# A change to a kernel

A Trainium2 kernel in raw Bass. Each change is traced through the code before it is run; then its result is given, and at the end why.

## The inputs

From the reference program:

~~~python
D_MODEL = 1024
BATCH = 1
SEQ = 256
DEPTH = 1
DEC_BATCH = 1
DEC_SEQ = 64
PAST_LEN = 128
CHUNK = 64
LEFT_CHUNKS = 8
ATT_WINDOW = LEFT_CHUNKS * CHUNK
BAND = ATT_WINDOW + CHUNK
N_HEADS = 16
HEAD_DIM = 64
D_ATT = N_HEADS * HEAD_DIM
MAX_REL = 128
N_REL = 2 * MAX_REL + 1
D_CONV = D_MODEL
CONV_WIDTH = 31
N_EXPERTS = 32
TOP_K = 4
D_EXPERT = D_MODEL
SWIGLU_LIMIT = 7.0
SWIGLU_ALPHA = 1.702
MOE_BLOCK = 128
LN_EPS = 1e-5
NEG_INF = -1e30
DN_ALPHA = (2 * DEPTH) ** 0.25
DN_BETA = (8 * DEPTH) ** -0.25
C_IN = 3 * D_ATT + 2 * D_CONV + 2 * D_MODEL
SPLITS = (D_ATT, 2 * D_ATT, 3 * D_ATT, 3 * D_ATT + D_CONV, 3 * D_ATT + 2 * D_CONV,
          3 * D_ATT + 2 * D_CONV + D_MODEL)
kernel_name = 'streaming_band_attn_conformer_conv_moe'
~~~

The reference program's inputs, by name, type and shape:

~~~text
x_prompt: float32 [1, 256, 1024]
x_sample: float32 [1, 64, 1024]
cache_k: float32 [1, 1, 128, 16, 64]
cache_v: float32 [1, 1, 128, 16, 64]
state_conv: float32 [1, 1, 30, 1024]
w_in: float32 [1, 1024, 7168]
b_in: float32 [1, 7168]
rel_bias: float32 [1, 16, 257]
w_att_o: float32 [1, 1024, 1024]
w_dw: float32 [1, 31, 1024]
b_dw: float32 [1, 1024]
conv_ln_g: float32 [1, 1024]
conv_ln_b: float32 [1, 1024]
w_pw: float32 [1, 1024, 1024]
w_out: float32 [1, 1024, 1024]
b_out: float32 [1, 1024]
ln1_g: float32 [1, 1024]
ln1_b: float32 [1, 1024]
w_router: float32 [1, 1024, 32]
b_router: float32 [1, 32]
w_gate: float32 [1, 32, 1024, 1024]
b_gate: float32 [1, 32, 1024]
w_up: float32 [1, 32, 1024, 1024]
b_up: float32 [1, 32, 1024]
w_down: float32 [1, 32, 1024, 1024]
b_down: float32 [1, 32, 1024]
ln2_g: float32 [1, 1024]
ln2_b: float32 [1, 1024]
~~~

## The kernel

This version passes the check below. Parts that the changes do not touch are left out, as marked.

~~~python
from contextlib import ExitStack
import concourse.bass as bass
from concourse import mybir
ALU = mybir.AluOpType
ACT = mybir.ActivationFunctionType
AXX = mybir.AxisListType.X
F32 = mybir.dt.float32
BF16 = mybir.dt.bfloat16
F16 = mybir.dt.float16
I32 = mybir.dt.int32
U32 = mybir.dt.uint32
P = 128
D = 1024
KC = D // P
NP_, NS_ = 256, 64
T = NP_ + NS_
TT = [(0, 128), (128, 128), (256, 64)]
H, HD = 16, 64
# ... lines 19 to 25 left out
E = 32
TOPK = 4
SLOTS = 32
Q = P // SLOTS
MAXB = T // SLOTS
MAXREL = 128
NREL = 2 * MAXREL + 1
REV = 384
ALPHA = 2.0 ** 0.25
# ... lines 35 to 39 left out
def encoder_step(nc, x_prompt, x_sample, cache_k, cache_v, state_conv, w_in, b_in, rel_bias, w_att_o,
# ... lines 41 to 43 left out
    rev_dram = nc.dram_tensor("rev_bias", [H, REV], F32, kind="Internal").ap()
    def rows(ap):
# ... lines 46 to 57 left out
    with ctx:
        WB = KC * D
        S0 = 6 * WB
        SB = ctx.enter_context(nc.sbuf_tensor("SB", [P, S0 + 7902], F32))
        PS = ctx.enter_context(nc.psum_tensor("PS", [P, 8, 512], F32))
        def view(off, *dims, rows=P):
            n = 1
            for d in dims:
                n *= d
            ap = SB[0:rows, off:off + n]
            if len(dims) == 2:
                ap = ap.rearrange("p (a b) -> p a b", a=dims[0])
            if len(dims) == 3:
                ap = ap.rearrange("p (a b c) -> p a b c", a=dims[0], b=dims[1])
            return ap
# ... lines 73 to 83 left out
        WG, WU, WD = (wbuf[2], wbuf[0]), (wbuf[1], wbuf[5]), (wbuf[4], wbuf[3])
        ring = [view(s * 4096, KC, 512) for s in range(2)]
# ... lines 86 to 99 left out
        xtok = view(3 * WB, 3, D)
# ... lines 101 to 103 left out
        x1T = view(3 * WB + 3072, KC, T)
# ... lines 105 to 109 left out
        mixT = xT
# ... lines 111 to 122 left out
        ln1g_bc, ln1b_bc = (view(S0 + 2560 + i * 1024, D) for i in range(2))
        xs = view(S0, 2560)
        yacc = view(S0 + 2560, 2560)
        M0 = S0 + 5120
# ... lines 127 to 133 left out
        ident = view(M0 + 1856, P)
        iota = view(M0 + 1984, E)
        gates = view(M0 + 2016, 3, E)
        rank = view(M0 + 2112, 3, E)
        rankT = view16(M0 + 2208, F16, T, rows=E)
# ... lines 139 to 144 stand in the diff
        slotno = view(M0 + 2778, 1)
        slotcol = view(M0 + 2466, MAXB)
        slotbase = view(M0 + 2476, MAXB)
        eps_c = view(M0 + 2486, 1)
        gcol = view(M0 + 2487, 3)
        onehot = view(M0 + 2490, E)
        wr = view(M0 + 512, KC, E)
        br_bc = view(M0 + 256, E)
        sm = M0 + 1024
        stats = view(sm, 3, 12)
        mv = view(sm + 36, 3, 2)
        rstd = view(sm + 42, 3)
# ... lines 157 to 160 left out
        R0 = S0 + 2560
        lg = view(R0, 3, E)
        top8 = view(R0 + 96, 3, 8)
        idx8 = view(R0 + 120, 3, 8).bitcast(U32)
        idxf = view(R0 + 144, 3 * TOPK)
        e4 = view(R0 + 168, 3, 4)
        ssum = view(R0 + 180, 3)
        rs4 = view(R0 + 184, 3)
        ntop = view(R0 + 188, 3)
        term = view(R0 + 192, 3, TOPK, E)
# ... lines 171 to 179 stand in the diff
        key = view(R1, E, rows=E)
        diag = view(R1 + 32, 3, E, rows=E)
        cols = view(R1 + 128, 3, rows=E)
        above = view(R1 + 132, 1, rows=E)
        at_place = view(R1 + 136, E, rows=E)
# ... lines 185 to 187 left out
        def sem(name):
            if name not in sems:
                sems[name] = ctx.enter_context(nc.semaphore(name))
            return sems[name]
        def apart(eng):
            eng.wait_ge(sem("tables_done"), 1)
        def load_halves(eng, buf, src, name, used=None, count=None):
            step = src.shape[1] // 2
            for h in range(2):
                if used is not None:
                    eng.wait_ge(sem(used[h]), count)
                eng.dma_start(buf[:, 4 * h:4 * h + 4, :], src[:, step * h:step * h + step, :]).then_inc(sem(f"{name}_{h}"), 16)
# ... lines 200 to 203 left out
        def x_part(tt, half):
            if tt < 2:
                return xs[:, D * tt + 512 * half:D * tt + 512 * half + 512]
            return xs[64 * half:64 * half + 64, 2 * D:2 * D + 512]
        block = ctx.enter_context(nc.Block())
        @block.sync
        def _(sp):
# ... lines 211 to 244 left out
            src = bass.AP(tensor=rev_dram.tensor, offset=0, ap=[[1, P], [REV, H], [1, 2 * P]])
            sp.dma_start(relb, src).then_inc(sem("relb_in"), 16)
# ... lines 247 to 249 left out
            sp.dma_start(nvp_v, vtok[:, 0:2, :]).then_inc(sem("v_out"), 16)
            sp.dma_start(nvs_v[PAST - NS_:PAST], vtok[0:NS_, 2, :]).then_inc(sem("v_out"), 16)
# ... lines 252 to 257 left out
            sp.dma_start(ln1g_bc, ln1_g.broadcast_to([P, D])).then_inc(sem("ln1_in"), 16)
            sp.dma_start(ln1b_bc, ln1_b.broadcast_to([P, D])).then_inc(sem("ln1_in"), 16)
            sp.dma_start(wr, w_router[0].rearrange("(p c) n -> p c n", p=P)).then_inc(sem("wr_in"), 16)
            sp.dma_start(br_bc, b_router.broadcast_to([P, E])).then_inc(sem("wr_in"), 16)
            for s in range(2):
                group(s, w_out_v[:, :, s, :], "ao_mm", 4 * (s + 1))
            sp.wait_ge(sem("ktok_ready"), 6)
            sp.dma_start(nkp_v, ktok[:, 0:2, :]).then_inc(sem("k_out"), 16)
            sp.dma_start(nks_v[PAST - NS_:PAST], ktok[0:NS_, 2, :]).then_inc(sem("k_out"), 16)
            sp.wait_ge(sem("ktok_mm"), 6)
# ... lines 268 to 279 stand in the diff
                for par in range(2):
                    used = sp.value_load(tbl[0:1, bass.ds(q * 2 + (par - 1), 1)], min_val=1, max_val=200)
                    e = sp.value_load(order[0:1, bass.ds(q * 2 + par, 1)], min_val=0, max_val=E - 1)
                    load_halves(sp, WG[par], weights(wg_v, e), f"wg{par}", ["gate_half", "gate_done"], used)
                    load_halves(sp, WU[par], weights(wu_v, e), f"wu{par}", ["up_half", "up_done"], used)
                    load_halves(sp, WD[par], weights(wd_v, e), f"wd{par}", ["down_half", "down_done"], used)
            used = sp.value_load(tbl[0:1, E - 1:E], min_val=1, max_val=200)
            sp.wait_ge(sem("gate_done"), used)
            sp.dma_start(WG[0][:, 0, :], ln2_g.broadcast_to([P, D])).then_inc(sem("ln2_in"), 16)
            sp.dma_start(WG[0][:, 1, :], ln2_b.broadcast_to([P, D])).then_inc(sem("ln2_in"), 16)
            for tt in range(2):
                sp.wait_ge(sem("y_ready"), tt + 1)
                sp.dma_start(y_prompt[0, P * tt:P * tt + P, :], WG[0][:, 2 + tt, :]).then_inc(sem("y_out"), 16)
            sp.wait_ge(sem("y_ready"), 3)
            sp.dma_start(y_sample[0], WG[0][0:NS_, 4, :]).then_inc(sem("y_out"), 16)
# ... lines 295 to 298 left out
        def _(pool):
            n = [0]
            def link(ins):
                n[0] += 1
                ins.then_inc(sem("pool_chain"), 1)
                pool.wait_ge(sem("pool_chain"), n[0])
            pool.sem_inc(sem("proj_evac"), 4)
            pool.sem_inc(sem("yadd"), 3)
            for name in ("gsig", "h_ready", "y_sb", "hT_ready", "bc_mm", "gath_mm"):
                pool.sem_inc(sem(name), 1)
            link(pool.memset(ident, 0.0))
            pool.affine_select(ident, ident, pattern=[[-1, P]], compare_op=ALU.not_equal, fill=1.0,
                               base=0, channel_multiplier=1).then_inc(sem("ident_ready"), 1)
            pool.memset(mean_w, 1.0 / D).then_inc(sem("consts"), 1)
            pool.memset(eps_c, EPS).then_inc(sem("consts"), 1)
# ... lines 314 to 325 left out
            for g in range(Q):
                s = slice(32 * g, 32 * g + 32)
                pool.tensor_copy(onehot[s, :], ident[s, s]).then_inc(sem("onehot_ready"), 1)
# ... lines 329 to 331 left out
            for tt, (_, r) in enumerate(TT):
                link(pool.tensor_scalar(xtok[0:r, tt, :], xtok[0:r, tt, :], ALPHA, None, ALU.mult))
                pool.tensor_tensor(xtok[0:r, tt, :], xtok[0:r, tt, :], bout_bc[0:r], ALU.add).then_inc(sem("xr_ready"), 1)
                pool.wait_ge(sem("xr_ready"), tt + 1)
# ... lines 336 to 341 left out
            for part in range(2):
                link(pool.tensor_copy(bias_lo, raw_lo))
                link(pool.tensor_tensor(raw_lo, raw_lo, bias_lo, ALU.subtract))
            pool.tensor_copy(bias_lo, raw_lo).then_inc(sem("bias_ready"), 1)
            pool.wait_ge(sem("bias_ready"), 1)
            link(pool.memset(tri, 1.0))
            pool.affine_select(tri, tri, pattern=[[1, P]], compare_op=ALU.is_ge, fill=0.0,
# ... lines 349 to 354 stand in the diff
                blocks = pool.value_load(nblk[0:1, bass.ds(k, 1)], min_val=1, max_val=MAXB)
                e = pool.value_load(order[0:1, bass.ds(k, 1)], min_val=0, max_val=E - 1)
                with pool.Fori(0, blocks) as b:
                    i = first + b
                    pool.wait_ge(sem("gath_mm"), i + 1)
                    pool.wait_ge(sem("tables_done"), 1)
                    pool.tensor_tensor(sel, rank[:, :, bass.ds(e, 1)].broadcast_to([P, 3, SLOTS]),
                                       iota.rearrange("p (a s) -> p a s", a=1).broadcast_to([P, 3, SLOTS]),
                                       ALU.subtract).then_inc(sem("sel_diff"), 1)
                    pool.wait_ge(sem("sel_diff"), i + 1)
                    pool.wait_ge(sem("tables_done"), 1)
                    pool.tensor_tensor(sel, sel, slotbase[:, bass.ds(b, 1)].rearrange("p (a s) -> p a s", a=1).broadcast_to([P, 3, SLOTS]),
                                       ALU.subtract).then_inc(sem("sel_off"), 1)
                    pool.wait_ge(sem("tables_done"), 1)
                    pool.wait_ge(sem("sel_off"), i + 1)
                    pool.tensor_scalar(sel, sel, 0.0, None, ALU.is_equal).then_inc(sem("sel_ready"), 1)
                    pool.wait_ge(sem("bc_mm"), i + 1)
                    pool.wait_ge(sem("tables_done"), 1)
                    pool.tensor_copy(hot[:, 0:1], onehot[:, bass.ds(e, 1)]).then_inc(sem("hot_ready"), 1)
                    pool.tensor_copy(hot16[:, 0:1], onehot[0:E, bass.ds(e, 1)]).then_inc(sem("hot_ready"), 1)
            total = pool.value_load(tbl[0:1, E:E + 1], min_val=1, max_val=200)
            pool.wait_ge(sem("gath_mm"), total + 1)
            pool.tensor_tensor(sel, sel, sel, ALU.subtract).then_inc(sem("sel_ready"), 1)
        @block.scalar
        def _(act):
            act.dma_start(par_rows[0:56, :], b_in.rearrange("a (c p) -> (a c) p", p=P)).then_inc(sem("par_in"), 16)
            act.dma_start(par_rows[56:64, :], b_dw.rearrange("a (c p) -> (a c) p", p=P)).then_inc(sem("par_in"), 16)
            act.dma_start(par_rows[64:72, :], conv_ln_g.rearrange("a (c p) -> (a c) p", p=P)).then_inc(sem("par_in"), 16)
# ... lines 383 to 387 left out
            def tile(i, s, t, dst, func, col):
                act.wait_ge(sem("proj_mm"), i * 8 + (s * 4 + t + 1))
                c = s * 4 + t
                act.activation(dst[:, bass.ds(c, 1), :].rearrange("p a n -> p (a n)"), PS[:, t, 0:T], func,
                               bias=parT[:, bass.ds(col + c, 1)]).then_inc(sem("proj_evac"), 1)
# ... lines 393 to 404 left out
            for b in range(4):
                act.wait_ge(sem("convout_mm"), b + 1)
                if b == 0:
                    act.wait_ge(sem("xr_ready"), 3)
# ... lines 409 to 428 left out
            for c in range(KC):
                act.activation(zc[:, c, :], zc[:, c, :], ACT.Silu, bias=parT[:, 72 + c:73 + c],
                               scale=parT[:, 64 + c:65 + c]).then_inc(sem("z_ready"), 1)
# ... lines 432 to 440 left out
            def evac_p(j):
# ... lines 442 to 447 left out
                act.copy(pt[0:64, 896:1024], PS[0:64, 4, 384:512]).then_inc(sem("pT_ready"), 1)
            def evac_o(j):
                act.wait_ge(sem("o_mm"), j + 1)
                act.copy(oT[:, j, :], PS[:, 5, 0:T]).then_inc(sem("o_ready"), 1)
# ... lines 452 to 457 left out
            for b in range(6):
                tt, half = b // 2, b % 2
                r = TT[tt][1]
                act.wait_ge(sem("ktok_mm"), b + 1)
                act.copy(ktok[0:r, tt, half * 512:half * 512 + 512], PS[0:r, 4 + b % 4, :]).then_inc(sem("ktok_ready"), 1)
            def std1(tt):
# ... lines 464 to 483 stand in the diff
                act.copy(xg, PS[:, 3, 256:512].rearrange("p (j q s) -> p j q s", j=2, q=Q)).then_inc(sem("xg_ready"), 1)
            act.wait_ge(sem("gath_mm"), 2)
# ... lines 486 to 502 stand in the diff
                act.wait_ge(sem("trx_mm"), i + 1)
                act.activation(tin, PS[:, 0, 0:256], ACT.Sigmoid, scale=SW_ALPHA).then_inc(sem("sig"), 1)
                act.wait_ge(sem("trh_mm"), i + 1)
                act.copy(hT, PS[:, 3, 0:256].rearrange("p (j q s) -> p j q s", j=2, q=Q)).then_inc(sem("hT_ready"), 1)
                act.wait_ge(sem("gath_mm"), i + 3)
# ... lines 508 to 511 left out
                act.copy(ysb, PS[:, 2, 256:512]).then_inc(sem("y_sb"), 1)
            for tt, (_, r) in enumerate(TT):
                if tt == 1:
                    act.wait_ge(sem("yadd"), total * 3 + 6)
# ... lines 516 to 519 left out
                act.activation(rstd[0:r, tt:tt + 1], mv[0:r, tt, 1:2], ACT.Sqrt, bias=eps_c[0:r]).then_inc(sem("std2"), 1)
                act.wait_ge(sem("shift2"), tt + 1)
                src = yacc[:, D * tt:D * tt + D] if tt < 2 else WG[0][0:64, 4, :]
                act.activation(WG[0][0:r, 2 + tt, :], src, ACT.Identity,
                               bias=shift[0:r, tt:tt + 1], scale=rstd[0:r, tt:tt + 1]).then_inc(sem("norm2"), 1)
        @block.vector
        def _(dve):
            n = [0]
            def link(ins):
                n[0] += 1
                ins.then_inc(sem("dve_chain"), 1)
                dve.wait_ge(sem("dve_chain"), n[0])
            for c in range(KC):
                dve.wait_ge(sem("xT_mm"), c + 1)
                dve.tensor_copy(xT[:, c, :], PS[:, c % 4, 0:T]).then_inc(sem("xT_ready"), 1)
# ... lines 535 to 618 left out
            for j in range(PAIRS):
                normalise(j)
                dve.wait_ge(sem("pw_mm"), j + 1)
                dve.tensor_tensor(mixT[:, j, :], PS[:, 6 + j % 2, 0:T], gb[:, j, :], ALU.mult).then_inc(sem("pw_evac"), 1)
# ... lines 623 to 626 left out
            for t in range(KC):
                dve.wait_ge(sem("ao_mm"), t + 1)
                ins = dve.tensor_tensor(ga[:, t, :], PS[:, t % 4, 0:T], ga[:, t, :], ALU.mult)
# ... lines 630 to 663 stand in the diff
            dve.tensor_copy(above_at[:, 0:E:3], iota[0:E, 0:11])
            dve.tensor_scalar(above_at[:, 2:E:3], iota[0:E, 0:10], -2.0, float(E - 3), ALU.mult, ALU.add)
# ... lines 666 to 703 stand in the diff
            link(dve.tensor_tensor(diag[:, 0, :], key, ident[0:E, 0:E], ALU.mult))
            link(dve.tensor_reduce(cols, diag, AXX, ALU.add))
            link(dve.tensor_scalar(key, key, cols[:, 0:1], None, ALU.is_gt))
            link(dve.tensor_reduce(above, key, AXX, ALU.add))
            dve.tensor_scalar(at_place, above_at, above, None, ALU.is_equal).then_inc(sem("at_place_ready"), 1)
# ... lines 709 to 725 stand in the diff
                    y = yacc[:, D * tt:D * tt + D].rearrange("p (q n) -> p q n", q=Q)
                    ps = PS[:, 4:8, 0:256]
                else:
# ... lines 729 to 735 stand in the diff
                e = dve.value_load(order[0:1, bass.ds(k, 1)], min_val=0, max_val=E - 1)
                with dve.Fori(0, blocks) as b:
                    i = first + b
                    dve.wait_ge(sem("gate_done"), i + 1)
                    dve.tensor_scalar(PS[:, 0, 0:256], PS[:, 0, 0:256], LIMIT, None, ALU.min).then_inc(sem("gmin"), 1)
                    dve.wait_ge(sem("sig"), i + 1)
                    dve.tensor_tensor(tin, tin, PS[:, 0, 0:256], ALU.mult).then_inc(sem("gsig"), 1)
# ... lines 743 to 745 left out
                    dve.wait_ge(sem("gsig"), i + 2)
                    dve.wait_ge(sem("upc"), i + 1)
                    dve.scalar_tensor_tensor(tin, PS[:, 1, 0:256], 1.0, tin, ALU.add, ALU.mult).then_inc(sem("h_ready"), 1)
# ... lines 749 to 751 left out
                    dve.wait_ge(sem("tables_done"), 1)
                    dve.tensor_copy(gcol.rearrange("p (t a) -> p t a", a=1), gates[:, :, bass.ds(e, 1)]).then_inc(sem("gcol_set"), 1)
                    dve.wait_ge(sem("bc_mm"), i + 2)
                    dve.wait_ge(sem("tables_done"), 1)
# ... lines 756 to 759 left out
            total = dve.value_load(tbl[0:1, E:E + 1], min_val=1, max_val=200)
            def var2(tt, src):
# ... lines 762 to 765 left out
                dve.bn_aggr(mv[0:r, tt, :], stats[0:r, tt, :]).then_inc(sem("var2"), 1)
# ... lines 767 to 796 left out
        def _(pe):
# ... lines 798 to 852 left out
            def values(s):
                pe.wait_ge(sem(f"ring{s}"), 16 * 7)
                for tt, (t0, r) in enumerate(TT):
                    bank = [0, 1, 2, 3, 6, 7][3 * s + tt]
# ... lines 857 to 932 left out
            for t in range(KC):
                s = t // 4
                if t % 4 == 0:
                    pe.wait_ge(sem(f"ring{s}"), 16 * 9)
# ... lines 937 to 943 left out
            for b in range(6):
                tt, half = b // 2, b % 2
                t0, r = TT[tt]
                if b >= 4:
                    pe.wait_ge(sem("ktok_ready"), b - 3)
                for c in range(4):
# ... lines 950 to 991 stand in the diff
            pe.wait_ge(sem("chosen_ready"), 1)
            def ranked(out, tt):
                m = TT[tt][1]
                for s in range(tt + 1):
                    r = TT[s][1]
                    for o in range(0, P, m):
# ... lines 998 to 1024 stand in the diff
                        r = slice(0, P) if tt < 2 else slice(64 * (q // 2), 64 * (q // 2) + 64)
                        ins = pe.matmul(PS[32 * q:32 * q + 32, 2, 0:256], sel[r, tt, :], x_part(tt, q // 2)[:, k],
                                        start=(tt == 0), stop=(tt == 2))
                ins.then_inc(sem("gath_mm"), 1)
            def turn_x(need):
                pe.wait_ge(sem("tin_x"), need)
# ... lines 1031 to 1040 stand in the diff
                    if c == KC // 2 - 1:
                        ins.then_inc(sem(half), 1)
                for q in range(Q):
                    r = slice(64 * (q // 2), 64 * (q // 2) + 64)
                    pe.matmul(PS[32 * q:32 * q + 32, bank, 0:256], hot[r, 0:1].broadcast_to([64, SLOTS]), bias_hm[r, which, q % 2, :],
                              start=False, stop=False)
                for q in range(Q):
                    r = slice(32 * q, 32 * q + 32)
                    ins = pe.matmul(PS[r, bank, 0:256], hot[r, 0:1].broadcast_to([32, SLOTS]), bias_lo[r, which, :],
                                    start=False, stop=True)
                ins.then_inc(sem(done), 1)
            def combine(i, tt):
                pe.wait_ge(sem("yadd"), i * 3 + (3 + tt))
                for q in range(Q):
                    r = slice(32 * q, 32 * q + 32)
                    if tt < 2:
                        out = PS[:, 4 + q, 0:256]
                    else:
# ... lines 1059 to 1085 stand in the diff
                            ins = tr(PS[:, 3, P * j:P * j + P], tin[:, j:256:2])
                        ins.then_inc(sem("trh_mm"), 1)
                        who = hot16[:, 0:1].broadcast_to([E, P])
                        pe.matmul(PS[:, 0, 256:512], who, rankT[:, 0:256], start=True, stop=True)
                        pe.matmul(PS[:, 1, 256:256 + NS_], who, rankT[:, 256:T], start=True, stop=True).then_inc(sem("bc_mm"), 1)
                        combine(i, 2)
                        turn_x(i + 2)
                        pe.wait_ge(sem("hT_ready"), i + 2)
                        for ck in range(KC):
                            if ck % 4 == 0:
                                pe.wait_ge(sem(f"wd{par}_{ck // 4}"), q * 16 + 16)
# ... lines 1097 to 1102 left out
            total = pe.value_load(tbl[0:1, E:E + 1], min_val=1, max_val=200)
            pe.wait_ge(sem("y_sb"), total + 1)
            pe.wait_ge(sem("scat_ready"), total + 1)
# ... lines 1106 to 1129 left out
~~~

## The check

Each version is built for the chip and then run in the instruction-level simulator with its race detector on. The run must end, and the outputs must be finite and agree with the reference within bounds. A version can fail by a data race, a semaphore race, a deadlock, NaN or inf, wrong values, a read of memory that it has not written, or a refusal by the build. The simulator fills memory that was never written with NaN and refuses most reads of bytes that still belong to an earlier tile.

## Change 1, to the kernel above

~~~diff
--- before.py
+++ after.py
@@ -139,6 +139,7 @@
         tbl = SB[E:E + 1, M0 + 2208:M0 + 2242].bitcast(I32)
         order = SB[E:E + 1, M0 + 2242:M0 + 2274].bitcast(I32)
         nblk = SB[E:E + 1, M0 + 2274:M0 + 2306].bitcast(I32)
+        tbl3 = SB[E:E + 1, M0 + 2306:M0 + 2322].bitcast(I32)
         sel = view(M0 + 2368, 3, SLOTS)
         hot = view16(M0 + 2464, BF16, 2)
         hot16 = view16(M0 + 2465, F16, 2, rows=E)
@@ -171,9 +172,11 @@
         chosen = view16(R0 + 576, BF16, 3, E)
         cnt = view(R0 + 752, E, rows=1)
         nb = view(R0 + 784, E, rows=1)
-        cum = view(R0 + 816, E, rows=1)
-        one_r = view(R0 + 848, E, rows=1)
-        above_n = view(R0 + 880, E, MAXB, rows=1)
+        sel0 = view(R0 + 2208, 3, SLOTS)
+        one_r = view(R0 + 816, E, rows=1)
+        starts = view(R0 + 848, E + 2, rows=1)
+        three = view(R0 + 1432, E // 2, rows=1)
+        above_n = view(R0 + 882, E, MAXB, rows=1)
         tri = view16(R0 + 2048, BF16, P)
         ones16 = view16(R0 + 2112, BF16, P)
         R1 = R0 + 1200
@@ -268,12 +271,12 @@
             load_halves(sp, WU[0], wu_v[0], "wu0")
             sp.wait_ge(sem("mix_ready"), KC)
             load_halves(sp, WD[0], wd_v[0], "wd0")
-            sp.wait_ge(sem("out_mm"), 6)
+            sp.wait_ge(sem("out_mm"), 3)
             load_halves(sp, WG[1], wg_v[1], "wg1")
             sp.wait_ge(sem("k_out"), 32)
             load_halves(sp, WU[1], wu_v[1], "wu1")
             sp.wait_ge(sem("v_out"), 32)
-            sp.wait_ge(sem("logit_mm"), 1)
+            sp.wait_ge(sem("logit_mm"), 2)
             load_halves(sp, WD[1], wd_v[1], "wd1")
             sp.wait_ge(sem("tables_done"), 1)
             with sp.Fori(1, E // 2) as q:
@@ -349,6 +352,10 @@
                                base=0, channel_multiplier=-1).then_inc(sem("tri_ready"), 1)
             pool.memset(ones16, 1.0).then_inc(sem("tri_ready"), 1)
             pool.wait_ge(sem("tri_ready"), 2)
+            pool.wait_ge(sem("rank_ready"), 1)
+            link(pool.tensor_tensor(sel0, rank[:, :, 0:1].broadcast_to([P, 3, SLOTS]),
+                                    iota.rearrange("p (a s) -> p a s", a=1).broadcast_to([P, 3, SLOTS]), ALU.subtract))
+            pool.tensor_scalar(sel0, sel0, 0.0, None, ALU.is_equal).then_inc(sem("sel0_ready"), 1)
             pool.wait_ge(sem("tables_done"), 1)
             with pool.Fori(0, E) as k:
                 first = pool.value_load(tbl[0:1, bass.ds(k, 1)], min_val=0, max_val=200)
@@ -464,20 +471,24 @@
                 r = TT[tt][1]
                 act.wait_ge(sem("var1"), tt + 1)
                 act.activation(rstd[0:r, tt:tt + 1], mv[0:r, tt, 1:2], ACT.Sqrt, bias=eps_c[0:r]).then_inc(sem("std1"), 1)
+            def turned_x1(tt):
+                act.wait_ge(sem("x1T_mm"), tt + 1)
+                act.copy(x1T[:, :, P * tt:P * tt + P], PS[:, 2 * tt:2 * tt + 2, :].rearrange("p b (c n) -> p (b c) n", c=4))\
+                   .then_inc(sem("x1T_a"), 1)
+            act.wait_ge(sem("xr_ready"), 3)
+            act.copy(xtok[64:128, 2, 512:D], xtok[0:64, 2, 512:D]).then_inc(sem("xr2_ready"), 1)
             std1(0)
+            act.wait_ge(sem("v_out"), 32)
+            turned_x1(0)
             std1(1)
+            turned_x1(1)
             std1(2)
-            act.wait_ge(sem("v_out"), 32)
-            for c in range(KC):
-                act.wait_ge(sem("x1T_mm"), c + 1)
-                act.copy(x1T[:, c, 0:NP_], PS[:, c, 0:NP_]).then_inc(sem("x1T_a"), 1)
-            act.wait_ge(sem("top_ready"), 1)
             for tt in range(3):
+                act.wait_ge(sem("top_ready"), 1 + tt // 2)
                 act.activation(e4[:, tt, :], top8[:, tt, 0:4], ACT.Exp, bias=ntop[:, tt:tt + 1],
                                accum_out=ssum[:, tt:tt + 1]).then_inc(sem("e4_ready"), 1)
             act.wait_ge(sem("rankT_mm"), 1)
             act.copy(rankT, PS[0:E, 5, 0:T]).then_inc(sem("rankT_ready"), 1)
-            act.wait_ge(sem("tables_done"), 1)
             def gathered():
                 act.copy(tin, PS[:, 2, 0:256]).then_inc(sem("tin_x"), 1)
             def turned():
@@ -486,17 +497,7 @@
             gathered()
             act.wait_ge(sem("trx_mm"), 1)
             turned()
-            for tt in range(3):
-                for half in range(2):
-                    if tt < 2:
-                        dst = yacc[:, D * tt:D * tt + D].rearrange("p (q c) -> p q c", c=KC)[:, :, 4 * half:4 * half + 4]
-                        src = x_part(tt, half).rearrange("p (c q) -> p q c", c=4)
-                        act.activation(dst, src, ACT.Copy, scale=ALPHA).then_inc(sem("y_init"), 1)
-            for half in range(2):
-                dst = yacc[64 * half:64 * half + 64, 2 * D:2 * D + 512].rearrange("p (q c) -> p q c", c=KC)
-                for k in range(2):
-                    src = x_part(2, k).rearrange("p (c q) -> p q c", c=4)[:, 64 * half:64 * half + 64, :]
-                    act.activation(dst[:, :, 4 * k:4 * k + 4], src, ACT.Copy, scale=ALPHA).then_inc(sem("y_init"), 1)
+            act.wait_ge(sem("tables_done"), 1)
             total = act.value_load(tbl[0:1, E:E + 1], min_val=1, max_val=200)
             with act.Fori(0, total) as i:
                 act.wait_ge(sem("gmin"), i + 1)
@@ -630,34 +631,80 @@
                 link(ins)
                 dve.tensor_tensor(mixT[:, t, :], mixT[:, t, :], ga[:, t, :], ALU.add).then_inc(sem("mix_ready"), 1)
             dve.wait_ge(sem("xr_ready"), 3)
-            for s in range(2):
-                for tt, (_, r) in enumerate(TT):
-                    dve.wait_ge(sem("out_mm"), 3 * s + tt + 1)
-                    c = slice(512 * s, 512 * s + 512)
-                    dve.tensor_tensor(xtok[0:r, tt, c], xtok[0:r, tt, c], PS[0:r, 3 * s + tt, :], ALU.add)\
-                       .then_inc(sem("x1_pre"), 1)
-                    dve.wait_ge(sem("x1_pre"), 3 * s + tt + 1)
-                    link(dve.bn_stats(stats[0:r, tt, 6 * s:6 * s + 6], xtok[0:r, tt, c]))
-                    if s == 1:
-                        dve.bn_aggr(mv[0:r, tt, :], stats[0:r, tt, :]).then_inc(sem("var1"), 1)
-                        dve.wait_ge(sem("std1"), tt + 1)
-                        link(dve.reciprocal(rstd[0:r, tt:tt + 1], rstd[0:r, tt:tt + 1]))
-                        dve.wait_ge(sem("ln1_in"), 32)
-                        v = xtok[0:r, tt, :]
-                        link(dve.tensor_scalar(v, v, mv[0:r, tt, 0:1], rstd[0:r, tt:tt + 1], ALU.subtract, ALU.mult))
-                        link(dve.tensor_tensor(v, v, ln1g_bc[0:r], ALU.mult))
-                        if tt < 2:
-                            ins = dve.tensor_tensor(xs[:, D * tt:D * tt + D].rearrange("p (c q) -> p c q", c=KC),
-                                                    v.rearrange("p (q c) -> p c q", c=KC),
-                                                    ln1b_bc.rearrange("p (q c) -> p c q", c=KC), ALU.add)
-                        else:
-                            for half in range(2):
-                                k = slice(4 * half, 4 * half + 4)
-                                ins = dve.tensor_tensor(x_part(2, half).rearrange("p (c q) -> p c q", c=4),
-                                                        v.rearrange("p (q c) -> p c q", c=KC)[:, k, :],
-                                                        ln1b_bc[0:r].rearrange("p (q c) -> p c q", c=KC)[:, k, :], ALU.add)
-                        ins.then_inc(sem("x1_ready"), 1)
+            dve.wait_ge(sem("xr2_ready"), 1)
+            def norm1(tt):
+                r = TT[tt][1]
+                v = xtok[0:r, tt, :]
+                dve.wait_ge(sem("out_mm"), tt + 1)
+                if tt < 2:
+                    w = v.rearrange("p (s n) -> p s n", s=2)
+                    dve.tensor_tensor(w, w, PS[:, 2 * tt:2 * tt + 2, :], ALU.add).then_inc(sem("x1_pre"), 1)
+                else:
+                    for s in range(2):
+                        c, k = slice(512 * s, 512 * s + 512), slice(64 * s, 64 * s + 64)
+                        ins = dve.tensor_tensor(xtok[0:r, 2, c], xtok[k, 2, c], PS[k, 4, :], ALU.add)
+                    ins.then_inc(sem("x1_pre"), 1)
+                dve.wait_ge(sem("x1_pre"), tt + 1)
+                for s in range(2):
+                    ins = dve.bn_stats(stats[0:r, tt, 6 * s:6 * s + 6], xtok[0:r, tt, 512 * s:512 * s + 512])
+                link(ins)
+                dve.bn_aggr(mv[0:r, tt, :], stats[0:r, tt, :]).then_inc(sem("var1"), 1)
+                dve.wait_ge(sem("std1"), tt + 1)
+                link(dve.reciprocal(rstd[0:r, tt:tt + 1], rstd[0:r, tt:tt + 1]))
+                dve.wait_ge(sem("ln1_in"), 32)
+                link(dve.tensor_scalar(v, v, mv[0:r, tt, 0:1], rstd[0:r, tt:tt + 1], ALU.subtract, ALU.mult))
+                link(dve.tensor_tensor(v, v, ln1g_bc[0:r], ALU.mult))
+                if tt < 2:
+                    ins = dve.tensor_tensor(xs[:, D * tt:D * tt + D].rearrange("p (c q) -> p c q", c=KC),
+                                            v.rearrange("p (q c) -> p c q", c=KC),
+                                            ln1b_bc.rearrange("p (q c) -> p c q", c=KC), ALU.add)
+                else:
+                    for half in range(2):
+                        k = slice(4 * half, 4 * half + 4)
+                        ins = dve.tensor_tensor(x_part(2, half).rearrange("p (c q) -> p c q", c=4),
+                                                v.rearrange("p (q c) -> p c q", c=KC)[:, k, :],
+                                                ln1b_bc[0:r].rearrange("p (q c) -> p c q", c=KC)[:, k, :], ALU.add)
+                ins.then_inc(sem("x1_ready"), 1)
+            for tt in range(3):
+                norm1(tt)
             dve.wait_ge(sem("x1_ready"), 3)
+            dve.wait_ge(sem("wr_in"), 32)
+            def largest(tiles, bank):
+                n = tiles.stop - tiles.start
+                link(dve.tensor_tensor(lg[:, tiles, :], PS[:, bank, 0:n * E].rearrange("p (t e) -> p t e", t=n),
+                                       br_bc.rearrange("p (a e) -> p a e", a=1).broadcast_to([P, n, E]), ALU.add))
+                for tt in range(tiles.start, tiles.stop):
+                    ins = dve.max(top8[:, tt, :], lg[:, tt, :])
+                link(ins)
+                dve.tensor_scalar(ntop[:, tiles], top8[:, tiles, 0], -1.0, None, ALU.mult).then_inc(sem("top_ready"), 1)
+            def shares(tiles):
+                n = tiles.stop - tiles.start
+                for tt in range(tiles.start, tiles.stop):
+                    ins = dve.max_index(idx8[:, tt, :], top8[:, tt, :], lg[:, tt, :])
+                link(ins)
+                at = slice(TOPK * tiles.start, TOPK * tiles.stop)
+                link(dve.tensor_copy(idxf[:, at].rearrange("p (t k) -> p t k", t=n), idx8[:, tiles, 0:TOPK]))
+                def by_expert(v):
+                    return v.rearrange("p (k a) -> p k a", a=1).broadcast_to([P, n * TOPK, E])
+                terms = term[:, tiles, :, :].rearrange("p t k e -> p (t k) e")
+                link(dve.tensor_tensor(terms, iota.rearrange("p (a e) -> p a e", a=1).broadcast_to([P, n * TOPK, E]),
+                                       by_expert(idxf[:, at]), ALU.is_equal))
+                dve.wait_ge(sem("e4_ready"), tiles.stop)
+                link(dve.reciprocal(rs4[:, tiles], ssum[:, tiles]))
+                link(dve.tensor_tensor(e4[:, tiles, :], e4[:, tiles, :],
+                                       rs4[:, tiles].rearrange("p (t a) -> p t a", a=1).broadcast_to([P, n, TOPK]), ALU.mult))
+                link(dve.tensor_tensor(terms, terms, by_expert(e4[:, tiles, :].rearrange("p t k -> p (t k)")), ALU.mult))
+                link(dve.tensor_tensor(term[:, tiles, 0:2, :], term[:, tiles, 0:2, :], term[:, tiles, 2:4, :], ALU.add))
+                link(dve.tensor_tensor(gates[:, tiles, :], term[:, tiles, 0, :], term[:, tiles, 1, :], ALU.add))
+                dve.tensor_scalar(chosen[:, tiles, :], gates[:, tiles, :], 0.0, None, ALU.is_gt).then_inc(sem("chosen_ready"), 1)
+            dve.wait_ge(sem("logit_mm"), 1)
+            largest(slice(0, 2), 5)
+            dve.wait_ge(sem("v_out"), 32)
+            dve.wait_ge(sem("x1T_mm"), 3)
+            for half in range(2):
+                ins = dve.tensor_copy(x1T[:, 4 * half:4 * half + 4, NP_:T], PS[:, 4 + 3 * half, 0:256].rearrange("p (c n) -> p c n", c=4))
+            ins.then_inc(sem("x1T_d"), 1)
+            shares(slice(0, 2))
             link(dve.tensor_copy(tie, iota[0:E, 0:E]))
             link(dve.memset(tie[:, 0:1], -1e6))
             link(dve.memset(tie[:, 1:2], 1e6))
@@ -666,38 +713,16 @@
             link(dve.tensor_scalar(above_at[:, 1:E:3], iota[0:E, 0:11], -2.0, float(E - 2), ALU.mult, ALU.add))
             link(dve.memset(above_at[:, 1:2], float(E - 1)))
             link(dve.memset(above_at[:, E - 1:E], float(E - 2)))
-            dve.wait_ge(sem("v_out"), 32)
-            dve.wait_ge(sem("x1T_mm"), 2 * KC)
-            dve.tensor_copy(x1T[:, :, NP_:T], PS[:, :, NP_:T]).then_inc(sem("x1T_d"), 1)
-            dve.wait_ge(sem("wr_in"), 32)
-            dve.wait_ge(sem("logit_mm"), 1)
-            link(dve.tensor_tensor(lg, PS[:, 0, 384:384 + 3 * E].rearrange("p (t e) -> p t e", t=3),
-                                   br_bc.rearrange("p (a e) -> p a e", a=1).broadcast_to([P, 3, E]), ALU.add))
-            for tt in range(3):
-                ins = dve.max(top8[:, tt, :], lg[:, tt, :])
-            link(ins)
-            dve.tensor_scalar(ntop, top8[:, :, 0], -1.0, None, ALU.mult).then_inc(sem("top_ready"), 1)
-            for tt in range(3):
-                ins = dve.max_index(idx8[:, tt, :], top8[:, tt, :], lg[:, tt, :])
-            link(ins)
-            link(dve.tensor_copy(idxf.rearrange("p (t k) -> p t k", t=3), idx8[:, :, 0:TOPK]))
-            def by_expert(v):
-                return v.rearrange("p (k a) -> p k a", a=1).broadcast_to([P, 3 * TOPK, E])
-            terms = term.rearrange("p t k e -> p (t k) e")
-            link(dve.tensor_tensor(terms, iota[:, 0:E].rearrange("p (a e) -> p a e", a=1).broadcast_to([P, 3 * TOPK, E]),
-                                   by_expert(idxf), ALU.is_equal))
-            dve.wait_ge(sem("e4_ready"), 3)
-            link(dve.reciprocal(rs4, ssum))
-            link(dve.tensor_tensor(e4, e4, rs4.rearrange("p (t a) -> p t a", a=1).broadcast_to([P, 3, TOPK]), ALU.mult))
-            link(dve.tensor_tensor(terms, terms, by_expert(e4.rearrange("p t k -> p (t k)")), ALU.mult))
-            link(dve.tensor_tensor(term[:, :, 0:2, :], term[:, :, 0:2, :], term[:, :, 2:4, :], ALU.add))
-            link(dve.tensor_tensor(gates, term[:, :, 0, :], term[:, :, 1, :], ALU.add))
-            dve.tensor_scalar(chosen, gates, 0.0, None, ALU.is_gt).then_inc(sem("chosen_ready"), 1)
+            link(dve.memset(one_r, 1.0))
+            link(dve.memset(starts, 0.0))
+            dve.wait_ge(sem("logit_mm"), 2)
+            largest(slice(2, 3), 6)
+            shares(slice(2, 3))
             dve.wait_ge(sem("rank_mm"), 1)
-            dve.wait_ge(sem("chosen_ready"), 1)
-            link(dve.tensor_tensor(rank, PS[:, 1, 0:3 * E].rearrange("p (t e) -> p t e", t=3), chosen, ALU.mult))
+            dve.wait_ge(sem("chosen_ready"), 2)
+            link(dve.tensor_tensor(rank, PS[:, 7, 0:3 * E].rearrange("p (t e) -> p t e", t=3), chosen, ALU.mult))
             dve.tensor_scalar(rank, rank, -1.0, None, ALU.add).then_inc(sem("rank_ready"), 1)
-            total_row = PS[0:E, 1, 3 * E:4 * E]
+            total_row = PS[0:E, 7, 3 * E:4 * E]
             dve.scalar_tensor_tensor(key, total_row, 64.0, tie, ALU.mult, ALU.subtract)
             link(dve.tensor_tensor(diag[:, 1, :], total_row, ident[0:E, 0:E], ALU.mult))
             dve.tensor_tensor(diag[:, 2, :], iota[0:E, 0:E], ident[0:E, 0:E], ALU.mult)
@@ -709,17 +734,29 @@
             dve.wait_ge(sem("gT_mm"), 1)
             dve.tensor_copy(scat, PS[:, 4, 0:T]).then_inc(sem("scat_ready"), 1)
             dve.wait_ge(sem("order_mm"), 1)
-            link(dve.tensor_copy(order, PS[0:1, 2, E:2 * E]))
-            link(dve.tensor_copy(cnt, PS[0:1, 2, 0:E]))
+            dve.tensor_copy(order, PS[0:1, 6, E:2 * E])
+            link(dve.tensor_copy(cnt, PS[0:1, 6, 0:E]))
             link(dve.tensor_tensor(above_n, cnt.rearrange("p (e a) -> p e a", a=1).broadcast_to([1, E, MAXB]),
                                    slotbase[0:1].rearrange("p (a b) -> p a b", a=1).broadcast_to([1, E, MAXB]), ALU.is_gt))
             link(dve.tensor_reduce(nb, above_n, AXX, ALU.add))
             link(dve.tensor_scalar(nb, nb, 1.0, None, ALU.max))
-            link(dve.memset(one_r, 1.0))
-            link(dve.tensor_tensor_scan(cum, one_r, nb, 0.0, ALU.mult, ALU.add))
-            link(dve.memset(tbl[:, 0:1], 0))
-            link(dve.tensor_copy(nblk, nb))
-            dve.tensor_copy(tbl[:, 1:E + 1], cum).then_inc(sem("tables_done"), 1)
+            link(dve.tensor_tensor_scan(starts[:, 1:E + 1], one_r, nb, 0.0, ALU.mult, ALU.add))
+            dve.tensor_copy(nblk, nb)
+            dve.tensor_copy(tbl, starts)
+            link(dve.scalar_tensor_tensor(three, starts[:, 1:E:2], 256.0, starts[:, 0:E:2], ALU.mult, ALU.add))
+            link(dve.scalar_tensor_tensor(three, starts[:, 2:E + 2:2], 65536.0, three, ALU.mult, ALU.add))
+            dve.tensor_copy(tbl3, three).then_inc(sem("tables_done"), 1)
+            for tt in range(2):
+                for half in range(2):
+                    dst = yacc[:, D * tt:D * tt + D].rearrange("p (q c) -> p q c", c=KC)[:, :, 4 * half:4 * half + 4]
+                    dve.tensor_scalar(dst, x_part(tt, half).rearrange("p (c q) -> p q c", c=4), ALPHA, None, ALU.mult)
+            dve.wait_ge(sem("gath_mm"), 2)
+            for half in range(2):
+                dst = yacc[64 * half:64 * half + 64, 2 * D:2 * D + 512].rearrange("p (q c) -> p q c", c=KC)
+                for k in range(2):
+                    src = x_part(2, k).rearrange("p (c q) -> p q c", c=4)[:, 64 * half:64 * half + 64, :]
+                    ins = dve.tensor_scalar(dst[:, :, 4 * k:4 * k + 4], src, ALPHA, None, ALU.mult)
+            link(ins)
             def add_tile(i, tt):
                 dve.wait_ge(sem("comb_mm"), i * 3 + (tt + 1))
                 if tt < 2:
@@ -729,7 +766,6 @@
                     y = yacc[:, 2 * D:2 * D + 512].rearrange("p (b n) -> p b n", b=2)
                     ps = PS[:, 4:6, 0:256]
                 dve.scalar_tensor_tensor(y, ps, gcol[:, tt:tt + 1], y, ALU.mult, ALU.add).then_inc(sem("yadd"), 1)
-            dve.wait_ge(sem("y_init"), 8)
             with dve.Fori(0, E) as k:
                 first = dve.value_load(tbl[0:1, bass.ds(k, 1)], min_val=0, max_val=200)
                 blocks = dve.value_load(nblk[0:1, bass.ds(k, 1)], min_val=1, max_val=MAXB)
@@ -950,42 +986,46 @@
                     ins = tr(PS[0:r, 4 + b % 4, P * c:P * c + P], kT[:, 4 * half + c, t0:t0 + r])
                 ins.then_inc(sem("ktok_mm"), 1)
             pe.wait_ge(sem("mix_ready"), KC)
-            for s in range(2):
-                pe.wait_ge(sem(f"ring{s}"), 16 * 10)
-                for tt, (t0, r) in enumerate(TT):
-                    if s == 1 and tt == 1:
-                        pe.wait_ge(sem("ktok_ready"), 6)
-                    for c in range(KC):
-                        ins = pe.matmul(PS[0:r, 3 * s + tt, :], mixT[:, c, t0:t0 + r], ring[s][:, c, :],
-                                        start=(c == 0), stop=(c == KC - 1))
-                    ins.then_inc(sem("out_mm"), 1)
-            def x1_chunk(tt, c):
-                half, k = c // 4, P * (c % 4)
-                return x_part(tt, half)[:, k:k + P]
-            def transposed(tiles):
+            def project(tt):
+                t0, r = TT[tt]
                 for c in range(KC):
-                    for tt in tiles:
-                        t0, r = TT[tt]
-                        src = x1_chunk(tt, c)
-                        o = 64 * (c // 4) if tt == 2 else 0
-                        ins = pe.transpose(PS[:, c, t0:t0 + r], src, ident[o:o + r, o:o + r])
-                    ins.then_inc(sem("x1T_mm"), 1)
+                    for s in range(2):
+                        if tt < 2:
+                            out = PS[:, 2 * tt + s, :]
+                        else:
+                            out = PS[64 * s:64 * s + 64, 4, :]
+                        ins = pe.matmul(out, mixT[:, c, t0:t0 + r], ring[s][:, c, :], start=(c == 0), stop=(c == KC - 1))
+                ins.then_inc(sem("out_mm"), 1)
+            def turn_x1(tt):
+                r = TT[tt][1]
+                pe.wait_ge(sem("x1_ready"), tt + 1)
+                for c in range(KC):
+                    src = x_part(tt, c // 4)[:, P * (c % 4):P * (c % 4) + P]
+                    o = 64 * (c // 4) if tt == 2 else 0
+                    out = PS[:, 2 * tt + c // 4, P * (c % 4):P * (c % 4) + P] if tt < 2 else PS[:, 4 + 3 * (c // 4), 64 * (c % 4):64 * (c % 4) + 64]
+                    ins = pe.transpose(out, src, ident[o:o + r, o:o + r])
+                ins.then_inc(sem("x1T_mm"), 1)
             def logits(tt):
                 t0, r = TT[tt]
                 for c in range(KC):
                     for o in range(0, P, r):
-                        ins = pe.matmul(PS[o:o + r, 0, 384 + E * tt:384 + E * tt + E], x1T[:, c, t0:t0 + r], wr[:, c, :],
+                        ins = pe.matmul(PS[o:o + r, 5 + tt // 2, E * (tt % 2):E * (tt % 2) + E], x1T[:, c, t0:t0 + r], wr[:, c, :],
                                         start=(c == 0), stop=(c == KC - 1))
                 return ins
-            pe.wait_ge(sem("x1_pre"), 6)
-            pe.wait_ge(sem("x1_ready"), 2)
-            transposed([0, 1])
-            pe.wait_ge(sem("x1T_a"), KC)
+            for s in range(2):
+                pe.wait_ge(sem(f"ring{s}"), 16 * 10)
+            project(0)
+            project(1)
+            turn_x1(0)
+            pe.wait_ge(sem("ktok_ready"), 6)
+            project(2)
             pe.wait_ge(sem("wr_in"), 32)
-            for tt in range(2):
-                logits(tt)
-            pe.wait_ge(sem("x1_ready"), 3)
-            transposed([2])
+            pe.wait_ge(sem("x1T_a"), 1)
+            logits(0)
+            turn_x1(1)
+            pe.wait_ge(sem("x1T_a"), 2)
+            logits(1).then_inc(sem("logit_mm"), 1)
+            turn_x1(2)
             pe.wait_ge(sem("x1T_d"), 1)
             logits(2).then_inc(sem("logit_mm"), 1)
             pe.wait_ge(sem("tri_ready"), 2)
@@ -998,27 +1038,26 @@
                         w = ones16[0:r, 0:m] if s < tt else tri[0:r, 0:m]
                         ins = pe.matmul(out[o:o + m], w, chosen[0:r, s, :], start=(s == 0), stop=(s == tt))
                 return ins
-            for tt in range(3):
-                ranked(PS[:, 1, E * tt:E * tt + E], tt)
+            for tt in range(2):
+                ranked(PS[:, 7, E * tt:E * tt + E], tt)
+            pe.wait_ge(sem("chosen_ready"), 2)
+            ranked(PS[:, 7, 2 * E:3 * E], 2)
             for s, (_, r) in enumerate(TT):
-                ins = pe.matmul(PS[:, 1, 3 * E:4 * E], ones16[0:r], chosen[0:r, s, :], start=(s == 0), stop=(s == 2))
+                ins = pe.matmul(PS[:, 7, 3 * E:4 * E], ones16[0:r], chosen[0:r, s, :], start=(s == 0), stop=(s == 2))
             ins.then_inc(sem("rank_mm"), 1)
             for tt, (t0, r) in enumerate(TT):
                 for q in range(Q):
                     ins = pe.matmul(PS[32 * q:32 * q + 32, 4, t0:t0 + r], gates[0:r, tt, :], ident[0:r, 0:r], start=True, stop=True)
             ins.then_inc(sem("gT_mm"), 1)
+            pe.wait_ge(sem("at_place_ready"), 1)
+            for k in range(2):
+                ins = pe.matmul(PS[0:1, 6, E * k:E * k + E], cols[:, 1 + k:2 + k], at_place, start=True, stop=True)
+            ins.then_inc(sem("order_mm"), 1)
             pe.wait_ge(sem("rank_ready"), 1)
             for tt, (t0, r) in enumerate(TT):
                 ins = tr(PS[0:E, 5, t0:t0 + r], rank[0:r, tt, :])
             ins.then_inc(sem("rankT_mm"), 1)
-            pe.wait_ge(sem("at_place_ready"), 1)
-            for k in range(2):
-                ins = pe.matmul(PS[0:1, 2, E * k:E * k + E], cols[:, 1 + k:2 + k], at_place, start=True, stop=True)
-            ins.then_inc(sem("order_mm"), 1)
-            def gather(need, free):
-                pe.wait_ge(sem("sel_ready"), need)
-                if free is not None:
-                    pe.wait_ge(sem("tin_x"), free)
+            def gather(sel):
                 for tt in range(3):
                     for q in range(Q):
                         k = slice(256 * (q % 2), 256 * (q % 2) + 256)
@@ -1031,10 +1070,12 @@
                 for j in range(2):
                     ins = tr(PS[:, 3, 256 + P * j:256 + P * j + P], tin[:, P * j:P * j + P])
                 ins.then_inc(sem("trx_mm"), 1)
-            def gate_or_up(bank, buf, loaded, count, which, half, done):
+            def gate_or_up(bank, buf, loaded, count, which, half, done, hot_count=None):
                 for c in range(KC):
                     if c % 4 == 0:
                         pe.wait_ge(sem(f"{loaded}_{c // 4}"), count)
+                    if c == 4 and hot_count is not None:
+                        pe.wait_ge(sem("hot_ready"), hot_count)
                     for q in range(Q):
                         ins = pe.matmul(PS[32 * q:32 * q + 32, bank, 0:256], xg[:, c % 2, c // 2, :],
                                         buf[:, c, 256 * q:256 * q + 256], start=(c == 0), stop=False)
@@ -1059,27 +1100,30 @@
                         out = PS[64 * (q // 2):64 * (q // 2) + 64, 4 + q % 2, 0:256]
                     ins = pe.matmul(out, scat[r, TT[tt][0]:sum(TT[tt])], ysb[r, :], start=True, stop=True)
                 ins.then_inc(sem("comb_mm"), 1)
+            pe.wait_ge(sem("sel0_ready"), 1)
+            gather(sel0)
+            turn_x(1)
             pe.wait_ge(sem("tables_done"), 1)
             pe.wait_ge(sem("bias_ready"), 1)
             pe.wait_ge(sem("bdown_in"), 64)
             pe.wait_ge(sem("rankT_ready"), 1)
-            gather(1, None)
-            turn_x(1)
             with pe.Fori(0, E // 2) as q:
-                starts = [pe.value_load(tbl[0:1, bass.ds(q * 2 + k, 1)], min_val=0, max_val=200) for k in range(3)]
+                three = pe.value_load(tbl3[0:1, bass.ds(q, 1)], min_val=0, max_val=200 * 65793)
+                starts = [three & 255, (three >> 8) & 255, three >> 16]
                 for par in range(2):
                     with pe.Fori(starts[par], starts[par + 1]) as i:
-                        pe.wait_ge(sem("hot_ready"), i * 2 + 2)
                         pe.wait_ge(sem("xg_ready"), i + 1)
                         pe.wait_ge(sem("gsig"), i + 1)
                         pe.wait_ge(sem("scat_ready"), i + 1)
-                        gate_or_up(0, WG[par], f"wg{par}", q * 16 + 16, 0, "gate_half", "gate_done")
+                        gate_or_up(0, WG[par], f"wg{par}", q * 16 + 16, 0, "gate_half", "gate_done", i * 2 + 2)
                         pe.wait_ge(sem("y_sb"), i + 1)
                         combine(i, 0)
                         pe.wait_ge(sem("h_ready"), i + 1)
                         gate_or_up(1, WU[par], f"wu{par}", q * 16 + 16, 1, "up_half", "up_done")
                         combine(i, 1)
-                        gather(i + 2, i + 1)
+                        pe.wait_ge(sem("sel_ready"), i + 2)
+                        pe.wait_ge(sem("tin_x"), i + 1)
+                        gather(sel)
                         pe.wait_ge(sem("hT_ready"), i + 1)
                         pe.wait_ge(sem("h_ready"), i + 2)
                         for j in range(2):
~~~

### Trace

1. Hunks in order.
- Views: new `tbl3` (partition 32, M0+2306..2322); `sel0` R0+2208..2304; `one_r` moved to R0+816; `starts` R0+848..882 replaces `cum`; `three` R0+1432..1448; `above_n` moved to R0+882.
- SP: `out_mm` 6→3, `logit_mm` 1→2.
- Pool: `sel0` built after `rank_ready`, before `tables_done`.
- ACT: copy of the second half of token tile 2 to partitions 64..127 (`xr2_ready`); x1T evacuated per tile; `top_ready` in two counts; first gather taken before `tables_done`; y init removed.
- DVE: `norm1` per tile; `largest`/`shares` per group; bank moves 0→5/6, 1→7, 2→6; packed table; y init added.
- PE: projection per tile, `turn_x1`, logits in banks 5/6, ranks in bank 7, order in bank 6 before rankT, `gather(sel0)` before the tables, packed starts, later `hot_ready` wait.

2. Projection banks. `project(0)` uses banks 0,1, `project(1)` 2,3, `project(2)` bank 4 at partitions 0..63 and 64..127. Banks 0..3 were the `ao_mm` banks, whose DVE reads end at `mix_ready` KC, waited. The `ktok` transposes use banks 4..7,4,5; `ktok_ready` 6 precedes `project(2)`. Two groups are open together in banks 0/1 (different banks) and in bank 4 (different quadrants). The Trainium skill's PSUM page makes groups in different quadrants of one bank independent. Closed.

3. Tile 2 addition. For s=1, inputs are `xtok[64:128, 2, 512:]` and `PS[64:128, 4, :]`, output at partitions 0..63. Who writes the upper partitions? `act.copy(xtok[64:128, 2, 512:D], ...)` after `xr_ready` 3, and DVE waits `xr2_ready` 1 before overwriting the copy's source. Only one input is PSUM. Lines 101-103 could name something else in that corner; they are left out.

4. x1 turning. `turn_x1(0)` writes banks 0,1 after `x1_ready` 1, past DVE's read. `turn_x1(1)` writes 2,3 after `x1_ready` 2. `turn_x1(2)` writes banks 4 and 7: chunks 0..3 come from rows 0..63, chunks 4..7 from rows 64..127. Could two row tiles meet in one bank? No, `4 + 3 * (c // 4)` separates them. Bank 4 was read before `x1_ready` 3; bank 7 was freed by `ktok_ready` 6. The ACT view `p b (c n) -> p (b c) n` has 4*128 = 512, a single stride. DVE reads `PS[:, 4 + 3 * half, 0:256]` as four 64-wide chunks, matching `64 * (c % 4)`.

5. Is there a cycle among ACT, DVE and PE? ACT order: std1(0), x1T 0, std1(1), x1T 1, std1(2). PE: project 0, 1, turn 0 (needs `std1` 1), project 2 (needs `ktok_ready`, issued earlier by ACT), logits 0 (needs `x1T_a` 1), turn 1 (needs `x1_ready` 2, thus `std1` 2, issued before x1T 1), logits 1, turn 2 (needs `std1` 3, which ACT issues after x1T 1, itself needing only turn 1). DVE norm1(2) needs `out_mm` 3, before turn 1. Then DVE: logit_mm 1, x1T_mm 3, copy, `x1T_d`, and PE logits(2). No cycle.

6. Logits. Tiles 0,1 at bank 5 columns 0..31, 32..63; tile 2 at bank 6, partitions 0 and 64. The start of tile 1 clears bits after tile 0's group is complete, so no sum is lost. DVE reads bank 5 after `logit_mm` 1, while PE writes 4 and 7, then 6. It reads bank 6 after count 2, while PE works in bank 7 (free by `x1T_d`). `chosen_ready` 1 covers tiles 0,1; count 2 precedes rank tile 2 and the totals. `e4_ready` counts 2 and 3 match `tiles.stop`; `top_ready` 1,1,2 matches `1 + tt // 2`. No collision.

7. Later banks. gT goes to bank 4 (x1T read finished), order to bank 6 after `at_place_ready` (DVE's bank 6 read earlier in its FIFO), rankT to bank 5, gather to bank 2 and turn_x to bank 3 (both free by `x1T_a` 2). Loop combines in banks 4..7 follow `scat_ready`, `rankT_ready` and `tables_done`. Ordered.

8. SBUF reuse by loads. `ring` is wbuf[0], which is `WG[1]`; `out_mm` 3 now means all three tiles, so the load is safe. `WD[1]` is wbuf[3] with xtok and x1T; `logit_mm` 2 is after every x1T read, and norm1's xtok reads precede. x1T writes keep their `v_out` wait. xs is now first written after `out_mm` 1 instead of 4. The unprinted views at S0 decide whether another engine still reads there; PE's earlier work is complete by that increment.

9. R0 scratch. `ln1g_bc`/`ln1b_bc` cover R0..R0+2048 and are read only in norm1, all before `largest`. `starts` ends at 882 where `above_n` begins; 882+320 = 1202 touches two words of `key` (R0+1200), but key's last reader is the linked reduce into `above`. `at_place` ends at R0+1368; lines 185-187 hold `tie` and `above_at` and are left out; 1432 leaves exactly 64 words for their two 32-word rows.

10. Table values. `starts[0]`=0, the scan fills 1..32, and 33 stays 0. `starts[:, 2:E + 2:2]` takes 2..32, 16 values. At q=0: s0+256*s1+65536*s2; at q=15: s30, s31, s32. Blocks total at most about 40+32 = 72, so the value stays below 2^24 and fp32 is exact. PE decodes by `& 255`, `>> 8`, `>> 16`; names `starts` and `three` are local to the PE function. Whether the value type supports `&` and `>>` is not printed; expressions lowered to registers are plausible. `tbl3` on partition 32 is disjoint from `rankT` (partitions 0..31), and `sel` starts at 2368.

11. First gather. Expert 0 has `tie` -1e6, so `above` is 0 and place 0 is expert 0; `sel0` with rank column 0 and no slot offset is block 0. Pool's i=0 still makes `sel_ready` 1, unused. `gather(sel0)` makes `gath_mm` 2 (initial 1). PE at i=0 waits `sel_ready` 2, which Pool gives after `gath_mm` 2. A middle trip i=5: PE waits 7; Pool's i=6 waits `gath_mm` 7, given by trip 4. Last trip: PE waits total+1, and Pool's tail waits `gath_mm` total+1 = 2+(total-1). Balanced.

12. `hot_ready` at i*2+2 is awaited at c==4, before the bias matmuls, the first reads of `hot`. Closed by `if c == 4`.

13. y init. Tiles 0,1 overwrite R0..R0+2048. External readers: chosen (`rank_mm`), cols and at_place (`order_mm`), top8 and ntop (`e4_ready` 3). All were awaited by DVE. Tile 2's R0+2048..2560 holds tri, ones16 and `sel0`; `dve.wait_ge(sem("gath_mm"), 2)` follows their last PE reads. DVE's own reads of `three` and `starts` precede the writes in a strict FIFO. The final `link(ins)` also covers the earlier y writes and the table copies before `value_load` and `add_tile`, since completion of a later instruction in that FIFO covers earlier ones.

14. ACT writes `tin` and `xg` before `tables_done`. Possible aliases printed in that part of M0 are `wr`, `br_bc` and stats; `gath_mm` 2 lies after `rank_ready`, so after all their reads. PE still waits `tables_done`, `bias_ready` and `rankT_ready` before the loop.

15. Weighing: no printed line yields a fault. The riskiest new access is `sel0` inside `yacc`, closed by the `gath_mm` 2 wait. Residual risk lies in the shift/mask expressions and in the unseen aliases of steps 3 and 8. The forecast is a pass.

Verdict before the run: it passes the check (chance of passing: 82 in 100).

### Result

The version failed with a data race.

~~~text
RaceCondition: Single-core race (core 0)
WRITE(SB) without proper synchronization with prior op READ(SB) which is DVE instruction #484, but this WRITE is only synchronized with DVE instructions through #483.
Prior Instruction I-1878 : DVE TensorCopy wait:S[dve_chain]>=86 out=[dt.int32@SB_set+1882306:[[57054, 1], [1, 16]]] in=[dt.float32@SB_set+53144:[[57054, 1], [1, 16]]]  update:S[tables_done]++1
Current Instruction I-1881 : DVE TensorScalarPtr out=[dt.float32@SB_set+52736:[[57054, 128], [8, 128], [1, 4]]] in=[dt.float32@SB_set+50176:[[57054, 128], [1, 128], [128, 4]], 1.189207115002721] op0=AluOpType.mult reverse0=False op1=AluOpType.bypass reverse1=False apply_transpose=False is_tensor_scalar_addr=False is_scalar_tensor_tensor=False is_tensor_tensor_scan=False negate_second_output=False 
~~~

## Trying a fix

Instruction #484, I-1878, is the copy of `three` into `tbl3`. It reads 16 words from 53144 (R0+1432) and increments `tables_done`. I-1881 is the first y init of tile 1; from 52736 it writes four words in every eight, so it rewrites those words. The DVE's last wait, `dve_chain` 86, covers only #483; queue order is not completion. The added y init without a wait set this off, so DVE must wait for `tables_done`. The same slip is in Pool: trip 1 rewrites `sel` after `gath_mm` 2. That count used to imply `sel_ready` 1, but `gather(sel0)` waits only for `sel0_ready`, so trip 0's `is_equal` is uncovered. A wait for `sel_ready` in the loop restores it; moving `three` would leave this second race.

~~~diff
--- before.py
+++ after.py
@@ -376,4 +376,5 @@
                     pool.wait_ge(sem("sel_off"), i + 1)
                     pool.tensor_scalar(sel, sel, 0.0, None, ALU.is_equal).then_inc(sem("sel_ready"), 1)
+                    pool.wait_ge(sem("sel_ready"), i + 1)
                     pool.wait_ge(sem("bc_mm"), i + 1)
                     pool.wait_ge(sem("tables_done"), 1)
@@ -747,4 +748,5 @@
             link(dve.scalar_tensor_tensor(three, starts[:, 2:E + 2:2], 65536.0, three, ALU.mult, ALU.add))
             dve.tensor_copy(tbl3, three).then_inc(sem("tables_done"), 1)
+            dve.wait_ge(sem("tables_done"), 1)
             for tt in range(2):
                 for half in range(2):
~~~

The DVE wait puts completion of the `tbl3` copy before every y init write. The Pool wait names the increment that trip i has just issued, so it cannot deadlock and orders trip 1's write of `sel` after trip 0's last use. No count or address changes. The later y init and the loop had not all been reached when the message came, so a third missing order, perhaps through left-out lines, remains the main risk. A pass is likely. Chance of passing: 83 in 100.

The patched version passed the check.

The pass confirms that `dve.wait_ge(sem("tables_done"), 1)` cures the reported race. "it rewrites those words" says too much: the named write hits eight of the sixteen, and the half = 1 write hits the other eight. The Pool hunk follows from the code, but no run tested it alone. It makes the `hot` copies wait for the `is_equal` in every trip, although only trip 1's write of `sel` lacked the order: from trip 2 on, the `gath_mm` wait already implies it. The patched version was not run on a chip.

## Why change 1 failed

The rule, from the message, is that this checker does not accept queue order on DVE for a write over an earlier read. Before the change, ACT did the y init, after `act.wait_ge(sem("tables_done"), 1)`.

A chip would very likely be unharmed (not run). The Trainium skill calls the VectorE queue strict FIFO, and two 512-element instructions lie between this 16-element read and the write. Its measured same-engine hazard is a read after a write, and one intervening DVE op removes it.

The trace in hindsight. Step 13 went wrong: "DVE's own reads of `three` and `starts` precede the writes in a strict FIFO." It found the overlap of `yacc` with R0 scratch, then accepted queue order as enough for the check. The kernel's own `link` after dependent DVE instructions, and `dve.wait_ge(sem("x1_pre"), tt + 1)` after DVE's own increment, showed that the kernel does not take DVE queue order for completion where a read follows a write; the message extends that to a write over an earlier read. The copy from `three` has no `link`, and the next DVE wait, `gath_mm` 2, comes after the tile 0 and tile 1 writes. For `starts` the step's conclusion holds, through the `link` up to #483, not through the FIFO.

Step 11 called the `sel` counts "Balanced" too early: they rule out a deadlock but leave Pool's trip 1 write of `sel` without a wait for trip 0's `is_equal`. The patched version supplies that wait; whether the checker would report its absence is not run. Step 15's "no printed line yields a fault" is false for the same reason as step 13: the lines of the reported race are all printed.

To carry over. When work moves onto the engine that last read the scratch it overwrites, find the semaphore wait covering that engine's last read; under this check, queue order on DVE does not stand in for it.
